# A change to a kernel

A Trainium2 kernel in Tile. Each change is traced through the code before it is run; then its result is given, and at the end why.

## The inputs

From the reference program:

~~~python
D_MODEL = 1024
BATCH = 1
SEQ = 512
DEPTH = 2
F32 = jnp.float32
NEG = -1e30
LN_EPS = 1e-5
RMS_EPS = 1e-6
DN_ALPHA = (2.0 * DEPTH) ** 0.25
DN_BETA = (8.0 * DEPTH) ** -0.25
A_HEADS = 4
A_DK = 128
A_DV = 128
A_CHUNK = 64
A_KW = A_HEADS * A_DK
A_VW = A_HEADS * A_DV
B_WIDTH = 512
B_GROUP = 16
B_GROUPS = B_WIDTH // B_GROUP
B_STATE = 64
DT_MIN = 1e-3
DT_MAX = 1e-1
HEAD_DIM = 64
C_HEADS = 8
C_KV = 2
WINDOW = 128
D_HEADS = 8
D_KV = 2
MOBA_BLOCK = 256
MOBA_TOPK = 3
MOBA_QCHUNK = 64
C_QW = C_HEADS * HEAD_DIM
C_KVW = C_KV * HEAD_DIM
D_QW = D_HEADS * HEAD_DIM
D_KVW = D_KV * HEAD_DIM
EV_IN = 2 * A_KW + 2 * A_VW + B_WIDTH
EV_MIX = A_VW + B_WIDTH
OD_IN = C_QW + 2 * C_KVW + D_QW + 2 * D_KVW
OD_MIX = C_QW + D_QW
N_GROUPS = 4
EXP_PER_GROUP = 4
N_EXPERTS = N_GROUPS * EXP_PER_GROUP
EXP_HIDDEN = 256
EXP_TOPK = 2
kernel_name = 'hybrid_hgrn2_s5_swa_moba_hmoe'
~~~

The reference program's inputs, by name, type and shape:

~~~text
x: float32 [1, 512, 1024]
hgrn_lb_logits: float32 [3, 512]
ev_w_in: float32 [1, 1024, 2560]
ev_a_norm: float32 [1, 512]
ev_s5_a_re: float32 [1, 32, 64]
ev_s5_a_im: float32 [1, 32, 64]
ev_s5_log_dt: float32 [1, 32]
ev_s5_b_re: float32 [1, 32, 64, 16]
ev_s5_b_im: float32 [1, 32, 64, 16]
ev_s5_c_re: float32 [1, 32, 16, 64]
ev_s5_c_im: float32 [1, 32, 16, 64]
ev_s5_d: float32 [1, 512]
ev_s5_w_glu: float32 [1, 512, 1024]
ev_w_out: float32 [1, 1024, 1024]
od_w_in: float32 [1, 1024, 1536]
od_sinks: float32 [1, 8]
od_w_out: float32 [1, 1024, 1024]
ln1_g: float32 [2, 1024]
ln1_b: float32 [2, 1024]
moe_w_group: float32 [2, 1024, 4]
moe_b_group: float32 [2, 4]
moe_w_expert: float32 [2, 1024, 16]
moe_b_expert: float32 [2, 16]
moe_w_gate_up: float32 [2, 16, 1024, 512]
moe_w_down: float32 [2, 16, 256, 1024]
ln2_g: float32 [2, 1024]
ln2_b: float32 [2, 1024]
~~~

## The kernel

This version passes the check below. Parts that the changes do not touch are left out, as marked.

~~~python
from contextlib import ExitStack
import concourse.bass as bass
import concourse.tile as tile
from concourse import mybir
from concourse.masks import make_identity
F32 = mybir.dt.float32
F32R = mybir.dt.float32r
BF = mybir.dt.bfloat16
I32 = mybir.dt.int32
U8 = mybir.dt.uint8
AF = mybir.ActivationFunctionType
ALU = mybir.AluOpType
AX = mybir.AxisListType
PSUM = bass.MemoryType.PSUM
DRAM = bass.MemoryType.DRAM
MUL, ADD, SUB = ALU.mult, ALU.add, ALU.subtract
L = 512
D = 1024
KD = D // 128
NT = L // 128
ALPHA = 4.0 ** 0.25
NEXP = 16
NOV = 7
NTILE = NEXP + NOV
NUNIT = 13
AHEAD = 6
HGY = 7
PSP = ()
YB = 1, 2, 2, 3, 2
NTMP = 64
NPREP = 8
NFIRST = 4
SPT = 1
PRE = 3
# ... lines 35 to 40 stand in the diff
    return slice(i * n, (i + 1) * n)
def weave(main, *sides):
    wait = [0] * len(sides)
    done = [False] * len(sides)
    def poke(i):
        while wait[i] <= 0 and not done[i]:
            try:
                wait[i] = next(sides[i])
            except StopIteration:
                done[i] = True
    for _ in main:
        for i in range(len(sides)):
            wait[i] -= 1
            poke(i)
    for i in range(len(sides)):
        for _ in (sides[i] if not done[i] else ()):
            pass
def run_all(gen):
    for _ in gen:
        pass
class Ops:
    def __init__(self, alloc):
        self.alloc, self.ops = alloc, []
    def __call__(self, fn, *ins, out=None):
        self.ops.append([fn, ins, out, None])
        return len(self.ops) - 1
    def emit(self):
        ops = self.ops
        n = len(ops)
        ids = lambda o: [i for i in o[1] if isinstance(i, int)]
        height = [1] * n
        for k in reversed(range(n)):
            for i in ids(ops[k]):
                height[i] = max(height[i], height[k] + 1)
        ready, t = {}, 0.0
        left = set(range(n))
        while left:
            can = [(max([ready[i] for i in ids(ops[k])], default=0.0), k) for k in left
                   if all(i in ready for i in ids(ops[k]))]
            now = max(t, min(can)[0])
            k = max((k for a, k in can if a <= now), key=lambda k: (height[k], -k))
            fn, ins, out, _ = ops[k]
            o = ops[k][3] = self.alloc() if out is None else out
            fn(o, *[ops[i][3] if isinstance(i, int) else i for i in ins])
            left.remove(k)
            t = now + 1.0
            ready[k] = now + 2.6
            yield 1
class Stream:
    def __init__(self, T):
        self.T, self.units, self.hl = T, [], {}
        self.nl = self.ns = self.inx = 0
        self.raw = {}
        self.ahead_split, self.ahead_load, self.limit = 3, 2, None
        self.pool = lambda c: False
    def add(self, load, extra=False):
        self.units.append((load, extra))
        return 2 * (len(self.units) - 1)
    def load_upto(self, u, extra=True):
        lim = len(self.units) if self.limit is None else self.limit
        while self.nl < min(u + 1, lim):
# ... lines 102 to 104 left out
            t = T.rx.tile([128, 2048], F32, name="rx") if ex else T.unit(F32)
# ... lines 106 to 109 left out
    def split_upto(self, c):
        lim = 2 * (len(self.units) if self.limit is None else self.limit)
        while self.ns < min(c + 1, lim):
            u, h = divmod(self.ns, 2)
            self.load_upto(u + self.ahead_load)
            t = self.T.unit(F32R).rearrange("p (s f) -> p s f", s=2)
            src = self.raw[u][0][:, blk(h, 1024)]
            self.T.hilo(src, t[:, 0], t[:, 1], self.pool(self.ns))
            self.hl[self.ns] = t
            if h == 1:
                self.inx -= self.raw.pop(u)[1]
            self.ns += 1
    def get(self, c, ahead=None):
        self.split_upto(c + (self.ahead_split if ahead is None else ahead))
        t = self.hl.pop(c)
        return t[:, 0], t[:, 1]
class Trunk:
    def __init__(self, tc, ctx, ins, out, dbg=None):
        self.tc, self.nc, self.I, self.out, self.dbg = tc, tc.nc, ins, out, dbg or {}
        pool = lambda name, **k: ctx.enter_context(tc.tile_pool(name=name, **k))
        self.cst = pool("cst", bufs=1)
        self.up = pool("up", bufs=NUNIT)
        self.ps = pool("ps", bufs=1, space=PSUM)
        self.dr = pool("dr", bufs=1, space=DRAM)
        self.rx = None
        self.st = Stream(self)
# ... lines 136 to 138 left out
    def acc(self):
        return self.ps.tile([128, 512], F32, name="acc", bufs=4)
    def sd(self):
        return self.ps.tile([128, 512], F32, name="sd", bufs=2)
    def tp(self):
        return self.ps.tile([128, 512], F32, name="tp", bufs=2)
    def unit(self, dt):
        return self.up.tile([128, 2048], dt, name="u")
    def unit4(self, dt=F32R):
        return self.unit(dt).rearrange("p (k t) -> p k t", k=4)
    def hilo(self, src, hi, lo, pool=False):
        self.nc.scalar.copy(hi, src)
        (self.nc.gpsimd if pool else self.nc.vector).tensor_sub(lo, src, hi)
    def mm3(self, ps, ah, al, bh, bl, start, stop):
        nc = self.nc
        nc.tensor.matmul(ps, ah, bh, start=start, stop=False)
        nc.tensor.matmul(ps, ah, bl, start=False, stop=False)
        nc.tensor.matmul(ps, al, bh, start=False, stop=stop)
# ... lines 157 to 161 left out
    def consts(self):
# ... lines 163 to 170 left out
        self.x2d = self.dr.tile([L, D], F32, name="x2d")
# ... lines 172 to 203 left out
    def lnparams(self, g, b):
        nc = self.nc
        gt = self.mo.tile([128, D], F32, name="lng", bufs=1)
        bt = self.mo.tile([128, D], F32, name="lnb", bufs=1)
# ... lines 208 to 211 left out
        V = self.nc.vector
        t = lambda nm, dt=F32: pool.tile([128, n], dt, name="rq" + nm, bufs=4)
        h, m, y = t("h"), t("m"), t("i", I32)
        V.tensor_scalar(h, var, eps, 0.5, op0=ADD, op1=MUL)
# ... lines 216 to 226 left out
    def rsqrt(self, var, n, pool, eps=1e-5):
        z = pool.tile([128, n], F32, name="rqy", bufs=4)
        run_all(self.rsqrt_steps(z, var, n, pool, eps))
        return z
    def ln_stats(self, st, r, h):
        self.nc.vector.bn_stats(st[:, h, :], r[:, blk(h, 512)])
    def ln_center(self, st, r, mv):
        nc = self.nc
        nc.vector.bn_aggr(mv, st)
        for h in range(2):
            s = blk(h, 512)
            nc.vector.scalar_tensor_tensor(r[:, s], r[:, s], mv[:, 0:1], self.lnp[0][:, s], op0=SUB, op1=MUL)
    def ln_scale(self, r, rs, how):
        nc = self.nc
        for h, e in enumerate(how):
            s = blk(h, 512)
            if e == "V":
                nc.vector.scalar_tensor_tensor(r[:, s], r[:, s], rs, self.lnp[1][:, s], op0=MUL, op1=ADD)
            else:
                nc.scalar.activation(r[:, s], r[:, s], AF.Copy, scale=rs)
                nc.gpsimd.tensor_add(r[:, s], r[:, s], self.lnp[1][:, s])
    def plan(self):
        I, st, nc = self.I, self.st, self.nc
        sp = nc.sync
        def rows4(w, r0, c0, n=4, cols=512):
            def f(t):
                sp.dma_start(t.rearrange("p (k f) -> p k f", k=n),
                             w[r0:r0 + n * 128, c0:c0 + cols].rearrange("(k p) f -> p k f", p=128))
            return f
        c = self.c = {}
        def group(name, w, c0):
            c[name] = st.add(rows4(w, 0, c0))
            st.add(rows4(w, 512, c0))
        w = I["ev_w_in"][0]
        group("v", w, 1024)
        group("u", w, 2048)
        group("q", w, 0)
        group("f", w, 512)
        group("g", w, 1536)
        w = I["ev_s5_w_glu"][0]
        c["glu"] = st.add(rows4(w, 0, 0, 2, 1024))
        st.add(rows4(w, 256, 0, 2, 1024))
        w = I["ev_w_out"][0]
        for h in range(2):
            c[f"wo0{h}"] = st.add(rows4(w, 512, h * 512))
            st.add(rows4(w, 0, h * 512))
        def experts(layer):
            gu, dn = I["moe_w_gate_up"][layer], I["moe_w_down"][layer]
            c[f"moe{layer}"] = 2 * len(st.units)
            def unit(f):
                st.add(f, extra=True)
            unit(rows4(gu[0], 0, 0))
            for e in range(NEXP):
                unit(rows4(gu[e], 512, 0))
                if e + 1 < NEXP:
                    unit(rows4(gu[e + 1], 0, 0))
                unit(rows4(dn[e], 0, 0, 2, 1024))
        experts(0)
        self.end0 = len(st.units)
        w = I["od_w_in"][0]
        def kv(u):
            def f(t):
                v = t.rearrange("p (k m f) -> p k m f", k=4, m=2)
                for m in range(2):
                    sp.dma_start(v[:, :, m, :], I["od_w_in"][0][u * 512:(u + 1) * 512, 768 * m + 512:768 * m + 768]
                                 .rearrange("(k p) f -> p k f", p=128))
            return f
        c["kv"] = st.add(kv(0))
        st.add(kv(1))
        group("qc", w, 0)
        group("qd", w, 768)
        w = I["od_w_out"][0]
        def od_rows(m, h):
            def f(t):
                v = t.rearrange("p (k f) -> p k f", k=4)
                for b in range(2):
# ... lines 303 to 311 stand in the diff
    def chunk(self, c, ahead=None):
        hi, lo = self.st.get(c, ahead)
        f = lambda t: t.rearrange("p (k f) -> p k f", k=2)
        return f(hi), f(lo)
    def tok(self, c0, evac, sel):
        ac = [self.acc() for _ in range(4)]
        for c in range(4):
            hi, lo = self.chunk(c0 + c)
            for j in range(4):
                for kk in range(2):
                    k = 2 * c + kk
                    ah, al = self.xk(k, sel(j))
                    self.mm3(ac[j], ah, al, hi[:, kk], lo[:, kk], k == 0, k == 7)
                if c == 3:
                    evac(j, ac[j])
                yield
    def feat(self, c0, evac):
        ac = [self.acc() for _ in range(4)]
        for c in range(4):
            hi, lo = self.chunk(c0 + c)
            for j in range(4):
                for kk in range(2):
                    k = 2 * c + kk
                    bh, bl = self.xk(k, ALL)
                    self.mm3(ac[j], hi[:, kk, blk(j)], lo[:, kk, blk(j)], bh, bl, k == 0, k == 7)
                if c == 3:
                    evac(j, ac[j])
                yield
    def new_xT(self):
        self.xh = [self.unit4() for _ in range(2)]
        self.xl = [self.unit4() for _ in range(2)]
    def put_xT(self, src, tt):
        for h in range(2):
            self.hilo(self.transpose4(src, h), self.xh[h][:, :, blk(tt)], self.xl[h][:, :, blk(tt)])
    def even(self, x):
        nc, tc, I = self.nc, self.tc, self.I
        with ExitStack() as es:
            pj = es.enter_context(tc.tile_pool(name="pj", bufs=1))
            e5 = es.enter_context(ExitStack())
            self.s5 = e5.enter_context(tc.tile_pool(name="s5", bufs=1))
            self.new_xT()
            xr = [self.unit(F32) for _ in range(2)]
            rows = [xr[tt // 2][:, blk(tt % 2, 1024)] for tt in range(NT)]
            self.st.pool = lambda i: i in PSP
            self.s5_first()
            for tt in range(NT):
                nc.sync.dma_start(rows[tt], x[blk(tt), :])
                if tt == 0:
                    self.st.load_upto(0)
            self.st.load_upto(1)
            self.consts2()
            self.s5_loads()
            self.s5_clear()
            V = pj.tile([128, NT, 512], F32, name="V")
            U = pj.tile([128, 16, 4, 2, 16], F32, name="U")
            F = pj.tile([128, 4, 512], F32, name="F")
            Q = pj.tile([128, 4, 512], F32, name="Q")
            G = pj.tile([128, NT, 512], F32, name="G")
            c = self.c
            def steps(gen, n):
                i = 0
                for _ in gen:
# ... lines 374 to 377 left out
            for _ in range(NFIRST):
                next(prep)
            def values():
                ac = [self.acc() for _ in range(4)]
                def mm(j, W, k):
                    ah, al = self.xk(k, blk(j))
                    self.mm3(ac[j], ah, al, W[0][:, k % 2], W[1][:, k % 2], k == 0, k == 7)
                self.put_xT(rows[0], 0)
                W = [self.chunk(c["v"] + i, 1 - i) for i in range(2)]
                for j in range(NT):
# ... lines 388 to 390 left out
                    for k in range(4):
                        mm(j, W[k // 2], k)
                    yield 1
                for i in range(2, 4):
                    W = self.chunk(c["v"] + i)
                    for j in range(NT):
                        for k in range(2 * i, 2 * i + 2):
                            mm(j, W, k)
# ... lines 399 to 401 left out
            weave(values(), prep)
# ... lines 403 to 412 left out
            weave(self.tok(c["u"], put_u, lambda j: slice(j, None, 4)), tabs)
            def main():
                yield from self.feat(c["q"], lambda j, a: nc.scalar.activation(Q[:, j, :], a, AF.Silu))
                yield from self.feat(c["f"], lambda j, a: nc.scalar.activation(F[:, j, :], a, AF.Sigmoid))
                decay = self.hgrn_f(F, Q, pj)
                for _ in self.tok(c["g"], lambda j, a: nc.scalar.activation(G[:, j, :], a, AF.Silu), lambda j: blk(j)):
                    next(decay, None)
                    yield
                run_all(decay)
# ... lines 422 to 424 left out
            weave(main(), side())
            e5.close()
            self.hg = es.enter_context(tc.tile_pool(name="hg", bufs=1))
            weave(self.glu(), self.hgrn_main(V, G))
            self.hgrn_out_prep(V)
            self.wo_start(0)
            weave(self.wo_k(0, 0, (0, 1)), self.hgrn_out(V, G))
            run_all(self.wo_k(0, 0, (2, 3)))
    def hgrn_bounds(self, pj):
        nc, s5 = self.nc, self.s5
        V, lg = nc.vector, self.lbl
# ... lines 436 to 448 left out
    def hgrn_f(self, F, Q, pj):
        nc, V = self.nc, self.nc.vector
        A, B = [self.unit(F32).rearrange("p (h t) -> p h t", h=4) for _ in range(2)]
# ... lines 452 to 472 left out
    def hgrn_main(self, V, G):
        nc, hg, I = self.nc, self.hg, self.I
# ... lines 475 to 484 left out
        for i in range(2):
            a = hg.tile([128, 4, 128], F32, name=f"atm{i}")
            nc.gpsimd.memset(a, 0.0)
            atm.append(a)
            k = hg.tile([128, 2, 4, 128], F32, name=f"ktz{i}")
            nc.gpsimd.memset(k, 0.0)
            ktz.append(k)
# ... lines 492 to 494 left out
        for h in range(4):
            z = hg.tile([128, 128], F32, name=f"S{h}", bufs=3)
            nc.gpsimd.memset(z, 0.0)
            S.append(z)
# ... lines 499 to 514 left out
        for tt in range(NT):
            k, a = ktz[tt % 2], atm[tt % 2]
            prev = []
            for hh in range(2):
# ... lines 519 to 523 left out
                for c in range(2):
                    for h in (2 * hh, 2 * hh + 1):
                        if c == 0:
                            prev.append([S[h]])
                        else:
                            prev[h].append(S[h])
# ... lines 530 to 550 left out
    def hgrn_out_prep(self, O):
# ... lines 552 to 554 left out
        self.rsm = self.rsqrt(msf, 16, hg, 1e-6).rearrange("p (a b) -> p a b", a=NT)
        self.yh, self.yl = self.unit4(), self.unit4()
    def hgrn_out(self, O, G):
        nc = self.nc
        for tt in range(NT):
# ... lines 560 to 564 left out
        for tt in range(NT):
# ... lines 566 to 568 left out
            self.hilo(tp.rearrange("p (j t) -> p j t", j=4), self.yh[:, :, blk(tt)], self.yl[:, :, blk(tt)])
            yield 1
    def s5_first(self):
        nc, s5, I = self.nc, self.s5, self.I
        self.a16 = []
        for nm in ("re", "im"):
            t = s5.tile([16, 2, 64], F32, name="a" + nm)
            nc.sync.dma_start(t, I["ev_s5_a_" + nm][0].rearrange("(g r) p -> r g p", g=2))
            self.a16.append(t)
        self.ld = s5.tile([16, 2], F32, name="ld")
        nc.sync.dma_start(self.ld, I["ev_s5_log_dt"][0].rearrange("(g r) -> r g", g=2))
    def s5_loads(self):
        nc, s5, I = self.nc, self.s5, self.I
# ... lines 582 to 589 left out
        for nm in ("re", "im"):
# ... lines 591 to 593 left out
            self.cn.append(cn)
# ... lines 595 to 617 left out
    def s5_transposes(self):
# ... lines 619 to 624 left out
        for i in range(2):
# ... lines 626 to 630 left out
            self.C.append(c)
    def s5_prep(self):
        nc, s5, I = self.nc, self.s5, self.I
        V = nc.vector
# ... lines 635 to 647 left out
        def tt(a, b, op, out=None):
# ... lines 649 to 703 left out
        at = lambda i: [w[:, :, i - 1] for w in self.pw]
        o = at(1)
# ... lines 706 to 711 left out
        a2 = cmul(a1, a1, at(2))
        cmul(a2, a1, at(3))
        cmul(a2, a2, at(4))
# ... lines 715 to 719 left out
        self.e = [(kept(), kept()) for _ in range(7)]
# ... lines 721 to 724 left out
    def s5_inner(self):
# ... lines 726 to 729 left out
        for nm, x, y, op in (("re", self.fr, self.fi, SUB), ("im", self.fi, self.fr, ADD)):
# ... lines 731 to 734 left out
            self.Bb.append(o)
# ... lines 736 to 738 left out
    def s5_tables(self):
        V, s5 = self.nc.vector, self.s5
        Tc, Ts = [self.unit(F32).rearrange("p (r c) -> p r c", r=16) for _ in range(2)]
# ... lines 742 to 761 left out
        ps = slice(4 * q, 4 * q + 4)
# ... lines 763 to 788 left out
    def s5_batches(self, U):
        nc, s5, I = self.nc, self.s5, self.I
# ... lines 791 to 794 left out
        for q in range(4):
# ... lines 796 to 798 left out
            for i in range(2):
# ... lines 800 to 804 left out
                Vm.append(v)
# ... lines 806 to 827 left out
            for i in range(2):
# ... lines 829 to 831 left out
                dps.append(d.rearrange("p (r c) -> p r c", r=4))
# ... lines 833 to 858 left out
            Vv.tensor_add(Y[:, ps], Y[:, ps], yp.rearrange("c (r l f) -> c r l f", r=4, l=4))
            yield YB[4]
        self.Y = Y
    def glu_prep(self, U):
        nc = self.nc
        Y = self.Y
        Yg = self.unit4(F32)
        for l in range(4):
            nc.scalar.activation(Yg[:, l].rearrange("c (g r n) -> c r g n", g=2, n=16),
                                 Y[:, :, l].rearrange("c r (g n) -> c r g n", g=2), AF.Gelu_apprx_tanh)
        yield 2
        self.gh, self.gl = self.unit4(), self.unit4()
        for fb in range(4):
            tp = self.tp()
            for l in range(4):
                nc.tensor.transpose(tp[:, blk(l)], Yg[:, l, blk(fb)], self.idf)
            v = lambda t: t[:, fb, :].rearrange("p (c l) -> p l c", l=4)
            self.hilo(tp.rearrange("p (l c) -> p l c", l=4), v(self.gh), v(self.gl))
            yield 1
    def glu(self):
        nc = self.nc
        W = [self.st.get(self.c["glu"] + k, 3 - k) for k in range(4)]
        self.zh, self.zl = self.unit4(), self.unit4()
        for fb in range(4):
            z = []
            for half in range(2):
                a = self.acc()
                s = blk(4 * half + fb)
                for k in range(4):
                    self.mm3(a, W[k][0][:, s], W[k][1][:, s], self.gh[:, k, :], self.gl[:, k, :], k == 0, k == 3)
                z.append(a)
                yield
            if fb == 1:
                self.st.split_upto(self.c["glu"] + 4)
            sg = self.hg.tile([128, 512], F32, name="sg", bufs=2)
            nc.scalar.activation(sg, z[1], AF.Sigmoid)
            zz = self.hg.tile([128, 512], F32, name="zz", bufs=2)
            nc.vector.tensor_mul(zz, z[0], sg)
            self.hilo(zz, self.zh[:, fb, :], self.zl[:, fb, :])
    def wo_start(self, layer):
        self.wacc = [self.acc() for _ in range(NT)]
    def mixk(self, layer, i):
        first = layer == 0
        h, l = (self.zh, self.zl) if (i < 4) == first else (self.yh, self.yl)
        return h[:, i % 4, :], l[:, i % 4, :]
    def wo_k(self, layer, h, chunks):
        for c in chunks:
            hi, lo = self.chunk(self.c[f"wo{layer}{h}"] + c)
            for tt in range(NT):
                for kk in range(2):
                    i = 2 * c + kk
                    mh, ml = self.mixk(layer, i)
                    self.mm3(self.wacc[tt], mh[:, blk(tt)], ml[:, blk(tt)], hi[:, kk], lo[:, kk], i == 0, i == 7)
                yield
    def wo_finish(self, layer, x):
        nc, mo, I = self.nc, self.mo, self.I
        V = nc.vector
# ... lines 916 to 922 stand in the diff
        nc.gpsimd.dma_start(wg, I["moe_w_group"][layer].rearrange("(p k) e -> p k e", p=128))
        nc.gpsimd.dma_start(we, I["moe_w_expert"][layer].rearrange("(p k) e -> p k e", p=128))
        self.lnparams(I["ln1_g"][layer], I["ln1_b"][layer])
        b8 = mo.tile([128, KD], F32, name="b8", bufs=1)
        nc.gpsimd.dma_start(b8, I["ln1_b"][layer].rearrange("(p k) -> p k", p=128))
        bb = mo.tile([128, 20], F32, name="bb", bufs=1)
        nc.gpsimd.dma_start(bb[:, 0:4], I["moe_b_group"][layer].rearrange("(o e) -> o e", o=1).to_broadcast([128, 4]))
        nc.gpsimd.dma_start(bb[:, 4:20], I["moe_b_expert"][layer].rearrange("(o e) -> o e", o=1).to_broadcast([128, 16]))
        for t in self.xg:
            nc.gpsimd.memset(t, 0.0)
        nc.gpsimd.tensor_copy(wr[:, :, 0:4], wg)
        nc.gpsimd.tensor_copy(wr[:, :, 4:20], we)
        wb = mo.tile([128, KD, 20], F32, name="wb", bufs=1)
# ... lines 936 to 948 stand in the diff
        lpv = lp[:, 0:80].rearrange("p (a e) -> p a e", e=20)
# ... lines 950 to 965 stand in the diff
                nc.tensor.transpose(tp[:, blk(j)], res[tt][:, 4 * h + j::8], self.idf)
            nc.scalar.copy(xt1[tt // 2][:, tt % 2, 4 * h:4 * h + 4], tp.rearrange("p (j t) -> p j t", j=4))
        def store(tt):
            self.ln_scale(res[tt], rs[tt], "GG")
            nc.scalar.dma_start(self.x1d[blk(tt), :], res[tt])
            self.dump(f"x1_{layer}_{tt}", res[tt])
            ax = mo.tile([128, D], F32, name="row", bufs=6)
            nc.scalar.mul(ax, res[tt], ALPHA)
            return lambda: nc.scalar.dma_start(self.yd[blk(tt), :], ax)
        def logits(tt, ks):
            for k in ks:
                nc.tensor.matmul(lpv[:, tt, :], xt1[tt // 2][:, tt % 2, k], wr[:, k, :], start=k == 0, stop=k == KD - 1)
            if ks[-1] == KD - 1:
                V.scalar_tensor_tensor(lg[:, tt, :], lpv[:, tt, :], rs[tt], bb, op0=MUL, op1=ADD)
        def side():
            yield 10
            for k in range(KD):
                nc.tensor.matmul(lp[:, 80:100], self.onesf, wb[:, k, :], start=k == 0, stop=k == KD - 1)
                if k % 2:
                    yield 1
            V.tensor_add(bb, bb, lp[:, 80:100])
            for tt in range(NT):
                trans(tt, 0)
                yield 1
                trans(tt, 1)
                yield 1
                if tt < 2:
                    store(tt)()
                if tt == SPT:
                    st.load_upto(first // 2 + PRE, False)
                    st.pool, st.ahead_load = lambda i: True, 0
                    st.split_upto(first + NSP)
                    st.pool = lambda i: (i - first) % 6 == 3
                yield 1
                for k in range(0, KD, 2):
                    logits(tt, (k, k + 1))
                    yield 1
                yield 1
        weave(main(), side())
        starts = store(2), store(3)
        st.load_upto(first // 2 + EARLY, False)
        st.ahead_load = AHEAD
        self.dump(f"lg{layer}", lg)
        return lg, lambda: [f() for f in starts]
    def odd(self):
        nc, tc, I, c = self.nc, self.tc, self.I, self.c
        with ExitStack() as es:
            at = self.at = es.enter_context(tc.tile_pool(name="at", bufs=1))
            idb = at.tile([128, 128], BF, name="idb")
            nc.vector.tensor_copy(idb, self.idf)
            mf = at.tile([128, 256], F32, name="mf")
            nc.gpsimd.memset(mf, 0.0)
            nc.gpsimd.affine_select(out=mf[:, 0:128], in_=mf[:, 0:128], compare_op=ALU.is_gt, fill=-1e31, base=0,
                                    pattern=[[1, 128]], channel_multiplier=-1)
            nc.gpsimd.affine_select(out=mf[:, 128:256], in_=mf[:, 128:256], compare_op=ALU.is_ge, fill=-1e31, base=0,
                                    pattern=[[-1, 128]], channel_multiplier=1)
            mk = at.tile([128, 256], BF, name="mk")
            nc.gpsimd.tensor_copy(mk, mf)
            sk = at.tile([128, 8], F32, name="sk")
            nc.gpsimd.dma_start(sk, I["od_sinks"].to_broadcast([128, 8]))
            self.idb, self.mk, self.sk = idb, mk, sk
            self.QS = at.tile([128, 16, 512], F32R, name="QS")
            self.KH = at.tile([128, 2, 2, 512], F32R, name="KH")
            self.KL = at.tile([128, 2, 2, 512], F32R, name="KL")
            self.VH = at.tile([128, NT, 2, 128], F32R, name="VH")
            self.VL = at.tile([128, NT, 2, 128], F32R, name="VL")
            self.keys()
            def put_q(m):
                def f(j, a):
                    for b in range(2):
                        q = self.QS[:, 8 * m + 2 * j + b, :]
                        o, p = blk(b, 64), blk(1 - b, 64)
                        nc.scalar.copy(q[o], a[o])
# ... lines 1039 to 1049 stand in the diff
        st.pool = lambda c: False
        st.load_upto(c["kv"] // 2 + 1)
    def odd_start(self):
        st, c = self.st, self.c
        self.W = [self.chunk(c["kv"] + i, 3 - i) for i in range(4)]
        st.load_upto(c["qc"] // 2 + 1)
        self.new_xT()
        self.vacc = [self.acc()[:, 0:256].rearrange("p (m f) -> p m f", m=2) for _ in range(NT)]
    def kvw(self, k, m, s):
        return [t.rearrange("p k (m f) -> p k m f", m=2)[:, k % 2, m, s] for t in self.W[k // 2]]
    def odd_token(self, tt, r):
        self.nc.sync.dma_start(self.x2d[blk(tt), :], r)
        self.put_xT(r, tt)
        for k in range(KD):
            ah, al = self.xk(k, blk(tt))
            self.mm3(self.vacc[tt], ah, al, *self.kvw(k, ALL, slice(128, 256)), k == 0, k == 7)
    def keys(self):
        nc = self.nc
        for tt in range(NT):
            self.hilo(self.vacc[tt], self.VH[:, tt], self.VL[:, tt])
        for m in range(2):
            ka = self.sd()
            for k in range(KD):
                bh, bl = self.xk(k, ALL)
                self.mm3(ka, *self.kvw(k, m, slice(0, 128)), bh, bl, k == 0, k == 7)
            for g in range(2):
                o, p = blk(g, 64), blk(1 - g, 64)
                kh, kl = self.KH[:, m, g, :], self.KL[:, m, g, :]
                nc.scalar.copy(kh[o], ka[o])
                nc.vector.tensor_sub(kl[o], ka[o], kh[o])
                nc.scalar.copy(kh[p], ka[o])
                nc.vector.tensor_sub(kl[p], ka[o], kh[o])
    def attention(self):
        jobs = [(m, tt, g, p) for m in range(2) for tt in range(NT) for g in range(2) for p in range(2)]
        n = len(jobs)
        st = {}
        for i in range(n + 5):
            if i < n:
                st[i] = {}
                self.att_scores(jobs[i], st[i])
            if 1 <= i <= n:
                self.att_sum(jobs[i - 1], st[i - 1])
            if i < n:
# ... lines 1093 to 1102 stand in the diff
                self.att_exp(jobs[i], st[i])
            yield 1
    def att_scores(self, job, d):
        nc, at = self.nc, self.at
        m, tt, g, p = job
        k0 = max(0, tt - 1) if m == 0 else 0
        W = (tt + 1 - k0) * 128
        mask = self.mk[:, 256 - W:256] if m == 0 else self.mk[:, 128:256]
        mw = mask.shape[-1]
        st = at.tile([128, 6, 2], F32, name="st", bufs=4)
        one = W <= 256
        bank = None
        S = []
        for x in range(2):
            if bank is None or not one:
                bank = self.acc()
            o = bank[:, x * W:(x + 1) * W] if one else bank[:, :W]
            q = self.QS[:, 8 * m + 4 * g + 2 * p + x, blk(tt)]
            ks = slice(k0 * 128, (tt + 1) * 128)
            nc.tensor.matmul(o, q, self.KH[:, m, g, ks], start=True, stop=False)
            nc.tensor.matmul(o, q, self.KL[:, m, g, ks], start=False, stop=False)
            nc.tensor.matmul(o[:, W - mw:W], self.idb, mask, start=False, stop=True)
            S.append(o)
        if one:
            nc.vector.reduce_max(st[:, 0, :], bank[:, :2 * W].rearrange("p (i k) -> p i k", i=2), axis=AX.X)
        else:
            for x in range(2):
                nc.vector.reduce_max(st[:, 0, x:x + 1], S[x], axis=AX.X)
        d.update(S=S, st=st, W=W, k0=k0)
    def att_shift(self, job, d):
        nc, st = self.nc, d["st"]
        m, tt, g, p = job
        if m == 0:
            s2 = self.sk[:, 4 * g + 2 * p:4 * g + 2 * p + 2]
            nc.vector.scalar_tensor_tensor(st[:, 1, :], st[:, 0, :], 0.125, s2, op0=MUL, op1=ALU.max)
            nc.vector.tensor_scalar(st[:, 3, :], st[:, 1, :], -1.0, None, op0=MUL)
            nc.vector.tensor_sub(st[:, 2, :], s2, st[:, 1, :])
        else:
            nc.vector.tensor_scalar(st[:, 3, :], st[:, 0, :], -0.125, None, op0=MUL)
    def att_exp(self, job, d):
        nc, st, W = self.nc, d["st"], d["W"]
        P = d["P"] = self.at.tile([128, 2, 512], F32, name="P", bufs=5)
        for x in range(2):
            nc.scalar.activation(P[:, x, :W], d["S"][x], AF.Exp, scale=0.125, bias=st[:, 3, x:x + 1],
                                 accum_out=st[:, 4, x:x + 1])
        if job[0] == 0:
            nc.scalar.activation(st[:, 2, :], st[:, 2, :], AF.Exp)
    def att_sum(self, job, d):
        nc, st = self.nc, d["st"]
        if job[0] == 0:
            nc.vector.tensor_add(st[:, 4, :], st[:, 4, :], st[:, 2, :])
        nc.vector.reciprocal(st[:, 5, :], st[:, 4, :])
    def att_norm(self, job, d):
        nc, st, W, P = self.nc, d["st"], d["W"], d["P"]
        nc.vector.tensor_scalar(P[:, 0, :W], P[:, 0, :W], st[:, 5, 0:1], None, op0=MUL)
        nc.gpsimd.tensor_scalar(P[:, 1, :W], P[:, 1, :W], st[:, 5, 1:2], None, op0=MUL)
    def att_transpose(self, job, d):
        nc, P, nk = self.nc, d["P"], d["W"] // 128
        d["pt"] = []
        for b0 in range(0, nk, 2):
# ... lines 1163 to 1167 left out
            pt = self.at.tile([128, 2, 512], F32R, name="pt", bufs=4)
            self.hilo(tp[:, :nb * 256], pt[:, 0, :nb * 256], pt[:, 1, :nb * 256])
            d["pt"].append(pt)
    def att_values(self, job, d):
        m, tt, g, p = job
        po = d["po"] = self.sd()[:, :256]
        nk = d["W"] // 128
        for kb in range(nk):
            pt, b = d["pt"][kb // 2], kb % 2
            self.mm3(po, self.VH[:, d["k0"] + kb, m, :], self.VL[:, d["k0"] + kb, m, :],
                     pt[:, 0, blk(b, 256)], pt[:, 1, blk(b, 256)], kb == 0, kb == nk - 1)
    def att_out(self, job, d):
        m, tt, g, p = job
        hs = blk(g, 64)
        dh, dl = (self.yh, self.yl) if m == 0 else (self.zh, self.zl)
        v = lambda t: t[hs, 2 * p:2 * p + 2, blk(tt)]
        self.hilo(d["po"][hs, :].rearrange("p (i q) -> p i q", i=2), v(dh), v(dl), OUTP)
    def router(self, layer, lg):
        nc, mo = self.nc, self.mo
        V = nc.vector
        n = [0]
        def t(shape, dt=F32):
            n[0] += 1
            return mo.tile([128] + shape, dt, name=f"r{n[0]}", bufs=1)
# ... lines 1192 to 1201 left out
        V.tensor_reduce(gm, gl, axis=AX.X, op=ALU.max)
        V.tensor_tensor(e1, el, b16(M[:, 0]), op=ALU.is_lt)
        V.tensor_tensor(eg, gl, b4(gm), op=ALU.is_lt)
        V.scalar_tensor_tensor(e1, e1, 100.0, io16, op0=MUL, op1=ADD)
        V.scalar_tensor_tensor(eg, eg, 100.0, io4, op0=MUL, op1=ADD)
        V.tensor_reduce(M[:, 2], e1, axis=AX.X, op=ALU.min)
        V.tensor_reduce(gi, eg, axis=AX.X, op=ALU.min)
        V.tensor_tensor(e1, e1, b16(M[:, 2]), op=ALU.is_equal)
        V.tensor_tensor(eg, eg, b4(gi), op=ALU.is_equal)
# ... lines 1211 to 1215 left out
        V.scalar_tensor_tensor(ex, ex, 100.0, io16, op0=MUL, op1=ADD)
        V.tensor_reduce(M[:, 3], ex, axis=AX.X, op=ALU.min)
        V.tensor_mul(M, M, eg.unsqueeze(1).to_broadcast([128, 4, NT, 4]))
        V.reduce_sum(S, M, axis=AX.X)
# ... lines 1220 to 1233 left out
        V.tensor_tensor_scan(f2(inc), f2(self.rm8), f2(E), 0.0, op0=MUL, op1=ADD)
        V.tensor_tensor(P, inc, E, op=SUB)
# ... lines 1236 to 1246 left out
        V.tensor_scalar(ov, cnt, 128.5, None, op0=ALU.is_gt)
        V.tensor_scalar(fl, x, RINT, -RINT, op0=ADD, op1=ADD)
        V.scalar_tensor_tensor(ov, cnt, 256.5, ov, op0=ALU.is_gt, op1=ADD)
        V.scalar_tensor_tensor(pm, fl, -128.0, pos, op0=MUL, op1=ADD)
        V.scalar_tensor_tensor(ov, cnt, 384.5, ov, op0=ALU.is_gt, op1=ADD)
# ... lines 1252 to 1255 left out
        V.tensor_tensor_scan(io, self.one16, ov, 0.0, op0=MUL, op1=ADD)
        gp = t([NT])
        V.reduce_sum(gp, ge, axis=AX.X)
# ... lines 1259 to 1262 left out
        V.tensor_scalar(w, d, 1.0, None, op0=ADD)
        be, z, tl = t([8]), t([8]), t([8])
        V.reduce_sum(be, pe.rearrange("p e q -> p q e"), axis=AX.X)
        V.reciprocal(w, w)
        V.scalar_tensor_tensor(z, be, 15.0, eidq, op0=ADD, op1=SUB)
# ... lines 1268 to 1272 left out
        V.scalar_tensor_tensor(z, fl, 0.5, z, op0=ALU.is_gt, op1=MUL)
# ... lines 1274 to 1311 left out
    def xgT(self, s):
        xt = self.unit(F32R).rearrange("p (s k t) -> p s k t", s=2, k=8)
# ... lines 1314 to 1317 left out
    def gate_up(self, hp, xt, c, hi, lo):
        for kk in range(2):
            k = 2 * c + kk
            self.mm3(hp, xt[:, 0, k], xt[:, 1, k], hi[:, kk], lo[:, kk], k == 0, k == 7)
    def hidden(self, s, hp):
        nc, mo = self.nc, self.mo
        sl = mo.tile([128, 256], F32, name="sl")
        nc.scalar.activation(sl, hp[:, 0:256], AF.Silu)
        hh = mo.tile([128, 256], F32, name="hh")
        nc.vector.scalar_tensor_tensor(hh, hp[:, 256:512], self.gate[:, s:s + 1], sl, op0=MUL, op1=MUL)
        return hh
    def hiddenT(self, hh):
# ... lines 1330 to 1332 left out
        ht = self.mo.tile([128, 2, 256], F32R, name="ht")
        self.hilo(tp[:, :256], ht[:, 0], ht[:, 1])
        return ht
    def down(self, s, ht, W):
        nc, mo = self.nc, self.mo
        ys = mo.tile([128, D], F32, name="row", bufs=6)
        yp = [self.acc() for _ in range(2)]
        for k in range(2):
            hi, lo = W(k)
            for c in range(2):
                cs = blk(c, 512)
                self.mm3(yp[c], ht[:, 0, blk(k)], ht[:, 1, blk(k)], hi[:, cs], lo[:, cs], k == 0, k == 1)
# ... lines 1345 to 1348 left out
    def moe(self, layer, lg, start, before, after, finish):
        nc, tc, mo, I = self.nc, self.tc, self.mo, self.I
        st = self.st
        c = self.c[f"moe{layer}"]
        router = self.router(layer, lg)
        run_all(router)
# ... lines 1355 to 1359 left out
        st.split_upto(c + 4)
        xt = self.xgT(0)
        start()
        hp = self.acc()
        for q in range(2):
            self.gate_up(hp, xt, q, *self.chunk(c + q))
        c += 2
        for e in range(NEXP):
            for q in range(2, 4):
                self.gate_up(hp, xt, q, *self.chunk(c))
                c += 1
                if q == 2 and e == 2:
                    self.lnparams(I["ln2_g"][layer], I["ln2_b"][layer])
# ... lines 1373 to 1380 left out
            if e + 1 < NEXP:
                hp = self.acc()
                for q in range(2):
                    self.gate_up(hp, xt, q, *self.chunk(c))
# ... lines 1385 to 1388 left out
        gu, dn = I["moe_w_gate_up"][layer], I["moe_w_down"][layer]
        def load(o, u):
            r = self.rx.tile([128, 2048], F32, name="rx") if u < 2 else self.unit(F32)
# ... lines 1392 to 1398 left out
        def part(r, i, pool=False):
            t = self.unit(F32R).rearrange("p (s f) -> p s f", s=2)
# ... lines 1401 to 1403 left out
        def overflow(o, r0, W, xt):
            s = NEXP + o
            if o == 0:
                r0 = load(0, 0)
                W = [part(r0, i) for i in range(2)]
# ... lines 1409 to 1412 left out
            W += [part(r1, 2), part(r1, 3), part(r2, 4, True), part(r2, 5)]
            hp = self.acc()
            for i in range(4):
                self.gate_up(hp, xt, i, *[W[i][:, j].rearrange("p (k f) -> p k f", k=2) for j in range(2)])
# ... lines 1417 to 1422 left out
            Wd = W[4:]
            if o + 1 < NOV:
                W = [part(r0, i) for i in range(2)]
            self.down(s, ht, lambda k: (Wd[k][:, 0], Wd[k][:, 1]))()
            return r0, W, xt
# ... lines 1428 to 1432 left out
        mv = mo.tile([128, NT, 2], F32, name="bnmv4", bufs=1)
        for tt in range(NT):
            r = mo.tile([128, D], F32, name="row", bufs=6)
            nc.sync.dma_start(r, self.yd[blk(tt), :])
            rows.append(r)
        after()
        V = nc.vector
        rs = mo.tile([128, NT], F32, name="lnrs", bufs=1)
        nm = mo.tile([128, NT], F32, name="lnnm", bufs=1)
        g, b = self.lnp
        lo, hi = blk(0, 512), blk(1, 512)
        sts = [mo.tile([128, 2, 6], F32, name="bnst", bufs=4) for _ in range(NT)]
        def stats(tt):
            for h in range(2):
                self.ln_stats(sts[tt], rows[tt], h)
                yield 1
            V.bn_aggr(mv[:, tt, :], sts[tt])
            yield 1
        def scale(q):
            s = blk(q, 2)
            yield from self.rsqrt_steps(rs[:, s], mv[:, s, 1], 2, mo)
            yield 1
            V.scalar_tensor_tensor(nm[:, s], mv[:, s, 0], -1.0, rs[:, s], op0=MUL, op1=MUL)
            yield 1
        def norm(tt):
            r = rows[tt]
            nc.scalar.activation(r[:, hi], r[:, hi], AF.Identity, scale=rs[:, tt:tt + 1], bias=nm[:, tt:tt + 1])
            nc.gpsimd.tensor_mul(r[:, hi], r[:, hi], g[:, hi])
            if tt < 2:
                nc.gpsimd.tensor_add(r[:, hi], r[:, hi], b[:, hi])
            V.scalar_tensor_tensor(r[:, lo], r[:, lo], mv[:, tt, 0:1], g[:, lo], op0=SUB, op1=MUL)
            yield 1
            V.scalar_tensor_tensor(r[:, lo], r[:, lo], rs[:, tt:tt + 1], b[:, lo], op0=MUL, op1=ADD)
            yield 1
            if tt >= 2:
                V.tensor_add(r[:, hi], r[:, hi], b[:, hi])
# ... lines 1469 to 1473 left out
        run_all(each(stats, 0, 1))
        weave(each(stats, 2, 3), scale(0))
        weave(each(norm, 0, 1), scale(1))
        run_all(each(norm, 2, 3))
    def run(self):
        nc, tc, I = self.nc, self.tc, self.I
        st = self.st
# ... lines 1481 to 1483 left out
        for layer in range(2):
            if layer == 0:
                st.ahead_split, st.ahead_load, st.limit = 3, 2, self.c["moe0"] // 2
# ... lines 1487 to 1489 left out
            with ExitStack() as em:
                self.mo = em.enter_context(tc.tile_pool(name="mo", bufs=2))
                self.rx = em.enter_context(tc.tile_pool(name="rxp", bufs=4))
                self.xg = []
                for i in range(4):
                    self.xg.append(self.mo.tile([128, D], F32, name=f"xg{i}", bufs=1))
                st.ahead_load = 4
                st.limit = self.end0 if layer == 0 else None
                lg = self.wo_finish(layer, x if layer == 0 else self.x2d)
                if layer == 0:
                    self.moe(layer, *lg, self.odd_load, self.odd_start, self.odd_token)
                else:
                    self.moe(layer, *lg, lambda: None, lambda: None, lambda tt, r: nc.sync.dma_start(self.out[0, blk(tt), :], r))
# ... lines 1503 to 1530 left out
~~~

## The check

Each version is built for the chip and then run in the instruction-level simulator with its race detector on. The run must end, and the outputs must be finite and agree with the reference within bounds. A version can fail by a data race, a semaphore race, a deadlock, NaN or inf, wrong values, a read of memory that it has not written, or a refusal by the build. The simulator fills memory that was never written with NaN and refuses most reads of bytes that still belong to an earlier tile. Tile gives a tile its slot at its first write; tiles of one tag take their slots in the order in which the code first writes them, while other ready work may be reordered; a deadlock over slots is found when the kernel is built.

## Change 1, to the kernel above

~~~diff
--- before.py
+++ after.py
@@ -35,6 +35,7 @@
 NSP = 2
 EARLY = 8
 OUTP = False
+QD0, QD1, WO0, WO1 = 3, 1.2, 46, 1.6
 RINT = 12582912.0
 ALL = slice(None)
 def blk(i, n=128):
@@ -303,9 +304,9 @@
                     r0 = m * 512 + b * 256
                     sp.dma_start(v[b * 64:(b + 1) * 64], I["od_w_out"][0][r0:r0 + 256, blk(h, 512)].rearrange("(i p) f -> p i f", p=64))
             return f
-        for h in range(2):
-            c[f"wo1{h}"] = st.add(od_rows(0, h))
-            st.add(od_rows(1, h))
+        for m in range(2):
+            c[f"wo1{m}"] = st.add(od_rows(m, 0))
+            st.add(od_rows(m, 1))
         experts(1)
     def xk(self, k, s):
         return self.xh[k // 4][:, k % 4, s], self.xl[k // 4][:, k % 4, s]
@@ -916,7 +917,8 @@
         res, mv, sts, rs = [], [], [], []
         for tt in range(NT):
             r = mo.tile([128, D], F32, name="row", bufs=6)
-            nc.scalar.dma_start(r, x[blk(tt), :])
+            if layer == 0:
+                nc.scalar.dma_start(r, x[blk(tt), :])
             res.append(r)
         wr = mo.tile([128, KD, 20], F32, name="wr", bufs=1)
         wg, we = [mo.tile([128, KD, n], F32, name="wr" + str(n), bufs=1) for n in (4, 16)]
@@ -936,13 +938,17 @@
         nc.gpsimd.tensor_mul(wb, wr, b8.unsqueeze(2).to_broadcast([128, KD, 20]))
         def resid(tt, h, a):
             s = blk(h, 512)
-            V.scalar_tensor_tensor(res[tt][:, s], res[tt][:, s], ALPHA, a, op0=MUL, op1=ADD)
+            if layer == 0:
+                V.scalar_tensor_tensor(res[tt][:, s], res[tt][:, s], ALPHA, a, op0=MUL, op1=ADD)
+            else:
+                V.tensor_add(res[tt][:, s], self.res[tt][:, s], a)
             self.ln_stats(sts[tt], res[tt], h)
         W = [self.chunk(self.c[f"wo{layer}1"] + c, 3 - c) for c in range(4)]
         for tt in range(NT):
             sts.append(mo.tile([128, 2, 6], F32, name="bnst", bufs=4))
             mv.append(mo.tile([128, 2], F32, name="bnmv", bufs=4))
-            resid(tt, 0, self.wacc[tt])
+            if layer == 0:
+                resid(tt, 0, self.wacc[tt])
         lg = mo.tile([128, NT, 20], F32, name="lg", bufs=1)
         xt1 = [self.unit(F32).rearrange("p (h j t) -> p h j t", h=2, j=8) for _ in range(2)]
         lp = self.sd()
@@ -950,16 +956,19 @@
         first, st = self.c[f"moe{layer}"], self.st
         def main():
             for tt in range(NT):
-                a = self.acc()
-                for i in range(8):
-                    mh, ml = self.mixk(layer, i)
-                    hi, lo = W[i // 2]
-                    self.mm3(a, mh[:, blk(tt)], ml[:, blk(tt)], hi[:, i % 2], lo[:, i % 2], i == 0, i == 7)
-                    if i == 7:
-                        resid(tt, 1, a)
-                        self.ln_center(sts[tt], res[tt], mv[tt])
-                        rs.append(self.rsqrt(mv[tt][:, 1:2], 1, mo))
-                    yield
+                for h in range(layer ^ 1, 2):
+                    a = self.acc()
+                    n = 8 if layer == 0 else 4
+                    for i in range(n):
+                        mh, ml = self.mixk(layer, 8 - n + i)
+                        hi, lo = W[i // 2 + 2 * h * layer]
+                        self.mm3(a, mh[:, blk(tt)], ml[:, blk(tt)], hi[:, i % 2], lo[:, i % 2], i == 0, i == n - 1)
+                        if i == n - 1:
+                            resid(tt, h, a)
+                            if h:
+                                self.ln_center(sts[tt], res[tt], mv[tt])
+                                rs.append(self.rsqrt(mv[tt][:, 1:2], 1, mo))
+                        yield
         def trans(tt, h):
             tp = self.tp()
             for j in range(4):
@@ -1039,11 +1048,57 @@
                         nc.vector.tensor_sub(q[p], a[o], q[o])
                 return f
             run_all(self.feat(c["qc"], put_q(0)))
-            run_all(self.feat(c["qd"], put_q(1)))
-            self.yh, self.yl, self.zh, self.zl = [self.unit4() for _ in range(4)]
-            run_all(self.attention())
-            self.wo_start(1)
-            run_all(self.wo_k(1, 0, range(4)))
+            self.yh, self.yl = self.unit4(), self.unit4()
+            weave(self.attention(), self.attention_side(put_q(1)))
+    def attention_side(self, put):
+        c, st = self.c, self.st
+        now = [0]
+        def at(t):
+            d = max(0, int(t) - now[0])
+            now[0] += d
+            return d
+        n = 0
+        W = []
+        st.pool, st.ahead_load = lambda i: True, 1
+        for j in range(4):
+            a = self.acc()
+            for i in range(8):
+                if i % 2 == 0 and j == 0:
+                    W.append(self.chunk(c["qd"] + i // 2, min(1, 3 - i // 2)))
+                bh, bl = self.xk(i, ALL)
+                hi, lo = W[i // 2]
+                self.mm3(a, hi[:, i % 2, blk(j)], lo[:, i % 2, blk(j)], bh, bl, i == 0, i == 7)
+                if i == 7:
+                    put(j, a)
+                n += 1
+                yield at(QD0 + n * QD1)
+        del W
+        self.zh, self.zl = self.unit4(), self.unit4()
+        self.res = []
+        for q in range(2):
+            r = self.unit(F32).rearrange("p (a d) -> p a d", a=2)
+            self.nc.sync.dma_start(r, self.x2d[blk(q, 256), :].rearrange("(a p) d -> p a d", p=128))
+            self.res += [r[:, 0], r[:, 1]]
+        n = 0
+        yield at(WO0)
+        for h in range(2):
+            W = [self.chunk(c["wo10"] + 2 * h + i, 1 - i) for i in range(2)]
+            for tt in range(NT):
+                a = self.acc()
+                for i in range(4):
+                    mh, ml = self.mixk(1, i)
+                    hi, lo = W[i // 2]
+                    self.mm3(a, mh[:, blk(tt)], ml[:, blk(tt)], hi[:, i % 2], lo[:, i % 2], i == 0, i == 3)
+                    if i == 3:
+                        r = self.res[tt][:, blk(h, 512)]
+                        self.nc.vector.scalar_tensor_tensor(r, r, ALPHA, a, op0=MUL, op1=ADD)
+                    n += 1
+                    yield at(WO0 + n * WO1)
+                if tt in (1, 2):
+                    st.split_upto(c["wo10"] + 2 * h + 1 + tt)
+        for i in range(2, 4):
+            yield at(now[0] + 2)
+            st.split_upto(c["wo11"] + i)
     def odd_load(self):
         st, c = self.st, self.c
         st.ahead_split, st.ahead_load, st.limit = 3, 2, c["moe1"] // 2
@@ -1093,10 +1148,12 @@
                 self.att_shift(jobs[i], st[i])
             if 1 <= i <= n:
                 self.att_norm(jobs[i - 1], st[i - 1])
+            yield 1
             if i >= 5:
                 self.att_out(jobs[i - 5], st.pop(i - 5))
             if 3 <= i <= n + 2:
                 self.att_transpose(jobs[i - 3], st[i - 3])
+            yield 1
             if 4 <= i <= n + 3:
                 self.att_values(jobs[i - 4], st[i - 4])
             if i < n:
~~~

### Trace

1. The hunks in order.
   - Constants `QD0, QD1, WO0, WO1` are added.
   - `plan`: the wo1 units become (m0,h0), (m0,h1), (m1,h0), (m1,h1).
   - `wo_finish`: the row DMA runs for layer 0 only. `resid` for layer 1 adds `self.res` and an `acc` bank. The `wacc` residual is layer 0 only. `main` gets an h loop with n = 8 or 4.
   - `odd`: `feat(qd)`, `wo_start` and `wo_k` go, and `weave(attention, attention_side)` comes. It touches tags `u` (13 slots) and `acc` (4 banks), the `QS` columns 8..15, and reads `x2d`.
   - `attention`: three yields per trip instead of one.

2. Plan indices. With wo10 = w, wo11 = w+4. The side uses chunks w + 2h + i, which are the m0 rows of column half h; `mixk(1, i)` for i<4 gives `(i < 4) == first` = False, so `yh, yl`, which `att_out` writes for m == 0. `wo_finish` uses `W[i // 2 + 2 * h * layer]` of wo11 and `mixk(1, 4+i)`, which gives `zh, zl` with column i. Rows and halves agree. For layer 0, `range(layer ^ 1, 2)` is h=1 only, n=8, `mixk(0, i)`, `W[i // 2]`: unchanged arithmetic.

3. Weave clock. `weave` pokes the side first at main yield 1 and sets `wait[i]` to the yielded value, so code after `yield at(t)` is traced at main yield 1+int(t). Trip i of attention has yields 3i+1, 3i+2, 3i+3; the scores come after yield 3i, and `att_out(jobs[i-5])` between 3i+1 and 3i+2.

4. Is `QS` for m=1 written before job 16 reads it? `put(3)` is at n=31: int(3+37.2)=40, so yield 41. Scores of job 16 come after yield 48. `put(j)` for j=0..3 writes columns 8+2j+b with both partition halves, all 8 columns. This closes with 7 yields spare. Jobs 0 to 15 read columns 0..7, written by `feat(qc)` before the weave.

5. Is `yh` written before the side's matmuls? Token tile tt needs jobs 4tt..4tt+3. Job 3 goes out at i=8, before yield 26; job 7 at i=12, before 38; job 11 at i=16, before 50; job 15 at i=20, before 62. The h=0 reads begin at n = 0, 4, 8, 12: yields 47, 53, 59, 66. Each is later than its writer; the tightest is tt=3, 66 against 62. The h=1 reads are later still. `zh` is made at yield 42 and first written by job 16 at i=21, before 65.

6. Slots of `u`. Could program order ever hold more than 13? After `feat(qc)`, ahead 3 has split qd+0..2, and ahead_load 2 has loaded up to the second wo unit. Live: 4 x tiles, 3 splits, raw qd second unit, raw w units 1 and 2: 10. The qd+3 split makes 11, then one raw frees: 10; `yh, yl` at first write make 12. After qd, 4 splits and 4 x tiles end: 4 left. The z pair and the two residual units give 8.

7. The wo loop. First two chunks: 10, raw frees, 9. At h=0 tt=1, `split_upto(w+2)` loads unit 3 (10) and splits (11). At tt=2, w+3 makes 12, a raw frees, 11. Two chunks end: 9. At h=1 the targets are w+4 and w+5: again 12 at most, then 7, as the y pair ends too. The tail splits wo11+2 and +3; `load_upto` is held by `limit = c["moe1"] // 2`. That peaks at 9 and ends at 8. No trip exceeds 12.

8. `wo_finish`, layer 1. The y pair has had its last read in the side, so live is z 2, residual 2, W 4. When `tt == SPT` comes, the side has consumed 10+4+8+2 = 24 main steps, so both residual rows of the first unit are consumed (16 steps). Live, without the raw PRE loads: z 2, residual 1, W 4, xt1 1, plus 3 splits: 11. Whether the four PRE loads go to `rx` depends on the left-out load lines. Without the y pair the demand is no higher than the old order's.

9. `acc` banks. Attention holds one bank, or two for m=1 and W above 256, from scores to exp in the same trip; the new yields inside that span let the side open one accumulator. Each side accumulator is evacuated before the next opens. Peak 3 of 4. Two accumulation groups never share a bank, which matters because the Trainium skill's PSUM page says `start` clears written bits of the whole bank on each quadrant. `sd` and `tp` are untouched by the side. In `wo_finish` layer 1 no `wacc` exists and one `a` at a time is enough.

10. Residual data. `x2d` is written by `odd_token` for all four tiles before `odd` runs, and is a Tile DRAM tile, so the read waits on the writes' completion. `"(a p) d -> p a d"` on 256 rows gives a=0 for tile 2q, a=1 for 2q+1, matching `self.res`. The in-place `scalar_tensor_tensor` has one PSUM input and runs on VectorE, legal; each half gets ALPHA·x + y-part once per (tt,h). `tensor_add` then adds the z-part, again one PSUM input. The sum is the old formula in another order.

11. Row tiles and statistics. In layer 1 `res[tt]` is first written by `tensor_add`; both halves are written, with `ln_stats` for h=0 and h=1, before `ln_center`. Steps per tt are 8 as before, so `trans(tt, 0)` keeps its distance from `ln_center`, and tt=3's centre comes at step 32. Tag `row` holds at most 4 res plus 2 ax, 6 slots.

12. The splitter with `st.pool` True sends `tensor_sub` to GpSimd; its operands are raw and split tiles in SBUF, so the no-PSUM rule is kept. `att_out` still passes `OUTP` False, since `po` is PSUM. `wo_finish` calls `chunk(wo11+c, 3-c)` when all four are split, so it performs none.

13. Weighing: no fault was met. The riskiest new access is the tt=3 read of `yh` at yield 66 against the write before 62, closed by `WO0 = 46` and `WO1 = 1.6`; next is the `u` peak of 12 of 13. The left-out `load_upto` lines carry the residual doubt. The forecast is a pass.

Verdict before the run: it passes the check (chance of passing: 86 in 100).

### Result

The version passed the check.

## Why change 1 passed

A near version deadlocked:

~~~text
DeadlockException: Deadlock detected!
Tile u_5735 (needed by I-5925, InstTensorTensor from kernel.py::152) is waiting for a slot of tag 'u' (without tag= or offset=, a tile's tag is its name) of pool 'up' (bufs=13); all of that tag's slots are held by u_5257, u_5258, u_5259, u_5260, u_5631, u_5634, u_5661, u_5688, u_5691, u_5734, u_5785, u_5810, u_5813.
Tile sd_5981 (needed by I-5982, InstMatmult from kernel.py::155) is waiting for a slot of tag 'sd' (without tag= or offset=, a tile's tag is its name) of pool 'ps' (bufs=2); all of that tag's slots are held by sd_5894, sd_5939.
[cut]
~~~

From that version to this one:

~~~diff
--- before.py
+++ after.py
@@ -36,5 +36,5 @@
 EARLY = 8
 OUTP = False
-QD0, QD1, WOY = 1, 1, 1
+QD0, QD1, WO0, WO1 = 3, 1.2, 46, 1.6
 RINT = 12582912.0
 ALL = slice(None)
@@ -1053,12 +1053,17 @@
     def attention_side(self, put):
         c, st = self.c, self.st
-        yield QD0
+        now = [0]
+        def at(t):
+            d = max(0, int(t) - now[0])
+            now[0] += d
+            return d
+        n = 0
         W = []
-        st.pool = lambda i: True
+        st.pool, st.ahead_load = lambda i: True, 1
         for j in range(4):
             a = self.acc()
             for i in range(8):
                 if i % 2 == 0 and j == 0:
-                    W.append(self.chunk(c["qd"] + i // 2, 1))
+                    W.append(self.chunk(c["qd"] + i // 2, min(1, 3 - i // 2)))
                 bh, bl = self.xk(i, ALL)
                 hi, lo = W[i // 2]
@@ -1066,5 +1071,6 @@
                 if i == 7:
                     put(j, a)
-                yield 1
+                n += 1
+                yield at(QD0 + n * QD1)
         del W
         self.zh, self.zl = self.unit4(), self.unit4()
@@ -1074,6 +1080,6 @@
             self.nc.sync.dma_start(r, self.x2d[blk(q, 256), :].rearrange("(a p) d -> p a d", p=128))
             self.res += [r[:, 0], r[:, 1]]
-        yield QD1
         n = 0
+        yield at(WO0)
         for h in range(2):
             W = [self.chunk(c["wo10"] + 2 * h + i, 1 - i) for i in range(2)]
@@ -1088,8 +1094,10 @@
                         self.nc.vector.scalar_tensor_tensor(r, r, ALPHA, a, op0=MUL, op1=ADD)
                     n += 1
-                    yield 1 + n % 2 * WOY
-        for i in range(4):
+                    yield at(WO0 + n * WO1)
+                if tt in (1, 2):
+                    st.split_upto(c["wo10"] + 2 * h + 1 + tt)
+        for i in range(2, 4):
+            yield at(now[0] + 2)
             st.split_upto(c["wo11"] + i)
-            yield 3
     def odd_load(self):
         st, c = self.st, self.c
~~~

The tight place is tag `u` with 13 slots. As the side starts, it holds four x tiles, splits qd+0 to qd+2, and three raw units: 10. Splitting qd+3 gives 11, and its raw unit then frees: 10. `yh` and `yl` make 12.

The line that keeps it there is `W.append(self.chunk(c["qd"] + i // 2, min(1, 3 - i // 2)))`: the last chunk splits nothing further.

The near version passed 1 with `ahead_load` still 2. Its last `chunk` split the first wo chunk and loaded one more unit, making 12. `yh` took slot 13, and `yl` had none. The message lists 13 holders and a waiting `InstTensorTensor` at the `hilo` subtraction. The waiting u_5735 is likely `yl`, with u_5734 as `yh`.

The cycle is likely this: `att_out` waits for `yl`, so both `sd` tiles stay held. The `att_values` matmul waits for `sd`, and the later qd matmuls that would release the x tiles stand behind it on TensorE. The slot rule comes from the code's `bufs=NUNIT` and the message.

The new pacing is a second guard. By the near yields, tile 2 of `yh` would be read at main yield 47, but job 11 writes it between 49 and 50 (not run). `WO0` and `WO1` move that read to 59.

On a chip. No chip run of this version is shown, and a pass in the simulator leaves that open.

The trace in hindsight. The forecast was right. Steps 6 and 7 decided it: the counts 10, 11, 10, 12 and the later peaks of 12 recount correctly. Step 5's yields 47, 53, 59 and 66 against 26, 38, 50 and 62 also hold.

Step 8 is false in "consumed 10+4+8+2 = 24 main steps": the side first runs after main step 1, so 25 steps are traced. The conclusion about 16 steps stands.

Step 9 is false in "Two accumulation groups never share a bank": for W up to 256, `att_scores` puts the groups of x = 0 and x = 1 into one bank, one closed before the other starts. That is harmless, because `start` clears written bits and not data; what holds is that no two groups are open at once in one bank.

Step 8 also rested on left-out load lines for `rx`. The result shows that no slot deadlock arose in this build, but not that these loads went to `rx`.

Step 13 put the `yh` read ahead of the `u` count; the near run failed on `u`.

To carry over. When a weight stream's splitting is interleaved with a consumer that first writes its output tiles from the same tag, count the slots at each look-ahead call, including the last chunk's reach into the next group. Then compare the yield of the last write that each read needs with the yield of that read.
